# A change to a kernel

A Trainium2 kernel in raw Bass. Each change is traced through the code before it is run; then its result is given, and at the end why.

## The inputs

From the reference program:

~~~python
D_MODEL = 1024
BATCH = 1
SEQ = 1024
DEPTH = 1
D_MIX = D_MODEL
N_HEADS_A = 8
HEAD_DIM_A = 64
D_A = N_HEADS_A * HEAD_DIM_A
KV_RANK = 128
N_IDX_HEADS = 8
IDX_DIM = 32
TOPK_MAX = 256
Q_BLOCK = 128
N_POOL_GROUPS = 4
POOL_GROUP_DIM = 64
D_B = N_POOL_GROUPS * POOL_GROUP_DIM
POOL_WINDOWS = (2, 4, 8, 16)
D_C = D_MIX - D_A - D_B
CONV_WIDTH = 31
COL_Q = D_A
COL_KV = COL_Q + KV_RANK
COL_IQ = COL_KV + N_IDX_HEADS * IDX_DIM
COL_IK = COL_IQ + IDX_DIM
COL_IW = COL_IK + N_IDX_HEADS
COL_POOL = COL_IW + D_B
D_IN = COL_POOL + 2 * D_C
SPLIT_POINTS = (COL_Q, COL_KV, COL_IQ, COL_IK, COL_IW, COL_POOL)
N_EXPERTS = 16
N_EXPERT_GROUPS = 4
EXPERTS_PER_GROUP = N_EXPERTS // N_EXPERT_GROUPS
TOP_K = 2
D_EXPERT = 512
MOE_CHUNK = 2048
ALPHA = (2 * DEPTH) ** 0.25
BETA = (8 * DEPTH) ** -0.25
LN_EPS = 1e-5
kernel_name = "hymba_dsa_pool_conformer_groupmoe_deepnorm"
_drawn_inputs = setup_inputs
def setup_inputs(seed: int = 0) -> dict:
    key = jax.random.key(seed)
    ks = jax.random.split(key, 24)
    L = DEPTH
    nrm = lambda k, shape, s: jax.random.normal(k, shape, jnp.float32) * s
    return {
        "x": nrm(ks[0], (BATCH, SEQ, D_MODEL), 1.0),
        "w_in": nrm(ks[1], (L, D_MODEL, D_IN), D_MODEL ** -0.5),
        "kv_norm_g": 1.0 + nrm(ks[2], (L, KV_RANK), 0.02),
        "w_uk": nrm(ks[3], (L, N_HEADS_A, KV_RANK, HEAD_DIM_A), KV_RANK ** -0.5),
        "w_uv": nrm(ks[4], (L, N_HEADS_A, KV_RANK, HEAD_DIM_A), KV_RANK ** -0.5),
        "w_pool": nrm(ks[5], (L, N_POOL_GROUPS, POOL_GROUP_DIM, POOL_GROUP_DIM), POOL_GROUP_DIM ** -0.5),
        "pool_scale": 1.0 + nrm(ks[6], (L, D_B), 0.02),
        "conv_w": nrm(ks[7], (L, CONV_WIDTH, 1, D_C), CONV_WIDTH ** -0.5),
        "conv_b": nrm(ks[8], (L, D_C), 0.02),
        "conv_ln_g": 1.0 + nrm(ks[9], (L, D_C), 0.02),
        "conv_ln_b": nrm(ks[10], (L, D_C), 0.02),
        "w_o": nrm(ks[11], (L, D_MIX, D_MODEL), BETA * D_MIX ** -0.5),
        "ln1_g": 1.0 + nrm(ks[12], (L, D_MODEL), 0.02),
        "ln1_b": nrm(ks[13], (L, D_MODEL), 0.02),
        "router_w": nrm(ks[14], (D_MODEL, N_EXPERTS), D_MODEL ** -0.5),
        "router_bias": nrm(ks[15], (N_EXPERTS,), 0.01),
        "w_gate": nrm(ks[16], (L, N_EXPERTS, D_MODEL, D_EXPERT), D_MODEL ** -0.5),
        "w_up": nrm(ks[17], (L, N_EXPERTS, D_MODEL, D_EXPERT), D_MODEL ** -0.5),
        "w_down": nrm(ks[18], (L, N_EXPERTS, D_EXPERT, D_MODEL), BETA * D_EXPERT ** -0.5),
        "ln2_g": 1.0 + nrm(ks[19], (L, D_MODEL), 0.02),
        "ln2_b": nrm(ks[20], (L, D_MODEL), 0.02),
    }
def setup_inputs(seed=0):
    import zlib
    import numpy as np
    out = dict(_drawn_inputs(seed))
    spreads = {}
    factors = {'kv_norm_g': 8.0,
     'pool_scale': 12.993,
     'conv_b': 4.867,
     'conv_ln_g': 15.833,
     'conv_ln_b': 13.565,
     'ln2_g': 8.053,
     'ln2_b': 8.366}
    for name, (base, spread) in spreads.items():
        noise = np.random.default_rng([zlib.crc32(name.encode()), seed]).standard_normal(out[name].shape)
        drawn = base * np.exp(spread * noise) if base else spread * noise
        out[name] = __import__('jax').numpy.asarray(drawn.astype(out[name].dtype))
    for name, factor in factors.items():
        out[name] = (out[name] * factor).astype(out[name].dtype)
    return out
~~~

## The kernel

This version passes the check below. Parts that the changes do not touch are left out, as marked.

~~~python
from contextlib import ExitStack
import numpy as np
import concourse.bass as bass
from concourse import mybir
F32, F32R, I32, BF16 = mybir.dt.float32, mybir.dt.float32r, mybir.dt.int32, mybir.dt.bfloat16
ALU, ACT, AX = mybir.AluOpType, mybir.ActivationFunctionType, mybir.AxisListType
P = 128
S, D = 1024, 1024
NT, KT = S // P, D // P
HEADS, HD, RANK = 8, 64, 128
IHEADS, IDIM, TOPK = 8, 32, 256
FIRST_TOPK = TOPK // P
TAPS = 31
WINDOWS = (2, 4, 8, 16)
EXPERTS, GROUPS, PER_GROUP, DE = 16, 4, 4, 512
FT = DE // P
ALPHA = 2.0 ** 0.25
EPS = 1e-5
EPS2 = EPS / (ALPHA * ALPHA)
COL_KV, COL_IQ, COL_IK, COL_POOL, COL_CONV = 512, 640, 896, 936, 1192
TILES = 2 * S // P + EXPERTS - 1
MIN_TILES = 2 * S // P
BIG = 1e30
ROUNDS = 25
PAD_H, PAD_U = TAPS - 1, 16
KB = 1024
HALVES = [(0, 512), (512, 512)]
COLS = ([("ikw", COL_IK, HALVES)]
# ... lines 29 to 34 left out
UNITS = []
for _j, (_n, _c, _r) in enumerate(COLS):
    UNITS += [(_n, i, _j) for i in range(len(_r))]
    if _n == "iq1":
# ... lines 39 to 43 left out
PROJECTIONS = len(UNITS)
UNITS += [("key", i, None) for i in range(HEADS)] + [("val", i, None) for i in range(NT)]
BY_ACT = [n[:2] in ("kv", "ik", "iq", "ga", "po", "ms", "ke", "va") or n[0] == "q" for n, _, _ in UNITS]
BY_DVE = [n[:2] in ("iq", "a0", "a1", "iw", "mr") for n, _, _ in UNITS]
MIX_ORDER = [4, 5, 0, 1, 2, 3, 6, 7]
WIDTH = [(b + 1) * P for b in range(NT)]
AT = [sum(WIDTH[:b]) for b in range(NT)]
BLOCKS = [7, 6, 5, 4, 3, 2]
COLUMN = {b: i for i, b in enumerate(BLOCKS)}
COUNT_DVE, COUNT_ACT = [7, 6, 2], [5, 4, 3]
TAPS_FIRST = 8
TAPS_PE = 24
TAPS_EARLY = 18
TAPS_PER_ROUND = 4
IDX_PER_UNIT = 6
CHOICES = 7
IDX = ([(b, h) for hs in (range(4), range(4, IHEADS)) for b in BLOCKS[:2] for h in hs]
       + [(b, h) for b in BLOCKS[2:] for h in range(IHEADS)])
PAIRS = ([(0, 0), (0, 1), (3, 0), (0, 2), (3, 1), (0, 3), (3, 2), (1, 0), (3, 3), (1, 1), (2, 0), (1, 2), (2, 1), (1, 3),
          (2, 2), (2, 3)] + [(b, j) for b in range(4, NT) for j in range(HEADS // 2)])
PAIR_NO = {p: i for i, p in enumerate(PAIRS)}
SHORT_PAIRS = 16
def score_no(b, h):
    return 2 * PAIR_NO[b, h // 2] + h % 2
def groups(b):
    return [range(k, min(k + 2, b + 1)) for k in range(0, b + 1, 2)]
def last_pair(b):
    return max(p for p, x in enumerate(PAIRS) if x[0] == b)
def attention_steps():
    steps, ring, r_of = [], [], {}
    blocks = sorted(range(FIRST_TOPK, NT), key=lambda b: PAIR_NO[b, 0])
    choices = [("choose", b, k) for b in blocks for k in range(CHOICES)]
    waiting, ended = [], []
    def unit(*step, act, dve):
        r_of[step] = len(ring)
        steps.append((*step, len(ring)))
        ring.append((act, dve))
    def scores(p):
        b, j = PAIRS[p]
        while choices and any(x[1] == b for x in choices):
            steps.append(choices.pop(0))
        steps.append(("qk", b, j))
        for _ in range(min(4 if p < 2 else 2, len(choices))):
            steps.append(choices.pop(0))
    def product():
        b, j, n = waiting.pop(0)
        steps.append(("pv", b, j, n))
        if PAIR_NO[b, j] == last_pair(b) and n == len(groups(b)) - 1:
            ended.append(b)
    def exponentials(p):
        return [("exp", PAIRS[p][0], 2 * PAIRS[p][1] + h) for h in range(2)] if p < len(PAIRS) else []
    scores(0)
    scores(1)
    steps.extend(exponentials(0))
    steps.append(("conv0",))
    for i in range(2):
        for c in range(2):
            unit("pw", i, c, act=True, dve=False)
    ahead = 2
    for p, (b, j) in enumerate(PAIRS):
        while ahead < len(PAIRS) and ahead <= (p + 2 if p + 2 < SHORT_PAIRS else p + 1):
            scores(ahead)
            ahead += 1
        if p and p - 1 == last_pair(PAIRS[p - 1][0]):
            steps.append(("rl_set", PAIRS[p - 1][0]))
        while waiting:
            product()
        exps = exponentials(p + 1)
        for n in range(len(groups(b))):
            by_dve = b == NT - 1 and n == 3
            unit("pt", b, j, n, act=not by_dve, dve=by_dve)
            if n == 0 and ended:
                unit("rl", ended.pop(0), act=False, dve=True)
            if n and exps:
                steps.append(exps.pop(0))
            if len(waiting) == 2:
                product()
            waiting.append((b, j, n))
        steps.extend(exps)
        if p == len(PAIRS) - 2:
            for c in range(2):
                unit("cm", c, act=False, dve=True)
                steps.append(("csq", c))
    unit("cv", act=True, dve=False)
    steps.append(("rl_set", NT - 1))
    steps.append(("cr",))
    while waiting:
        product()
    for c in range(2):
        unit("cb", c, act=False, dve=True)
    unit("rl", ended.pop(0), act=False, dve=True)
    assert not choices and not ended
    return steps, [x for x, _ in ring], [x for _, x in ring], r_of
STEPS, RING_ACT, RING_DVE, RING_OF = attention_steps()
RING = {"pt", "rl", "pw", "cm", "cv", "cb"}
RL = [x[1] for x in STEPS if x[0] == "rl_set"]
RL_NO = {b: i for i, b in enumerate(RL)}
PT = [x for x in STEPS if x[0] == "pt"]
PT_NO = {x[1:4]: i for i, x in enumerate(PT)}
def seen(flags, k):
    return sum(flags[:k + 1])
def program(nc, a):
    ctx = ExitStack()
    with ctx:
        base = 16640
        def at(name, shape, dt, kb):
            return nc.alloc_sbuf_tensor_at(name, shape, dt, offset=base + int(kb * KB))
        def sem(name):
            return ctx.enter_context(nc.semaphore(name))
        CST, CC, SC, R1, R2, R3, END = 0, 13, 29, 47, 80, 116, 204
        ident = at("ident", [P, P], F32, CST)
        ones_rank = at("ones_rank", [P, P], F32, CST + 0.5)
        ones_conv = at("ones_conv", [P, P], F32, CST + 1)
        wuk = at("wuk", [P, HEADS, HD], F32, CST + 1.5)
        wuv = at("wuv", [P, HEADS, HD], F32, CST + 5.5)
        wpool = at("wpool", [P, 2, P], F32, CST + 9.5)
# ... lines 160 to 164 left out
        cT = at("cT", [P, S], F32, CC + 12)
        bias = at("bias", [P, sum(WIDTH)], F32, SC)
        iqT_hi = at("iqT_hi", [P, 2, 768], F32R, SC)
        x_tok = at("x_tok", [P, NT, D], F32, R1)
# ... lines 169 to 187 left out
        above = at("above", [P, S], F32, R2 + 16)
        tied = at("tied", [P, S], F32, R2 + 20)
        tie_no = at("tie_no", [P, S], F32, R2 + 24)
        qT = at("qT", [P, 4, S], F32, R2)
# ... lines 192 to 212 left out
        xb = at("xb", [P, 4, D], F32, R2)
        x1T = [at(f"x1T{i}", [P, 4, S], F32, kb) for i, kb in enumerate((128, 180))]
        raw = at("raw", [P, 6, 4 * DE], F32, SC)
        whi = at("whi", [P, 6, 4 * DE], F32R, 96)
# ... lines 217 to 243 left out
        RT = 160
# ... lines 245 to 276 left out
        ps = ctx.enter_context(nc.psum_tensor("ps", [P, 8, 512], F32))
        def pair(i):
            return ps[:, 2 * i:2 * i + 2, :].rearrange("p b n -> p (b n)")
# ... lines 280 to 282 left out
        def scores_at(u, width):
            return (ps[:, u % 4, :] if u < 2 * SHORT_PAIRS else pair(u % 2))[:, 0:width]
        def product_at(pair_no):
            return ps[:, 6 + pair_no % 2, 0:P]
        def probs_at(u):
            return probs[:, (u % 8) // 2, (u % 2) * 512:(u % 2) * 512 + 512] if u < 2 * SHORT_PAIRS else probs[:, u % 4, :]
        x1_d = nc.dram_tensor("x1_d", (P + S, D), F32, kind="Internal").ap()
        acc_d = nc.dram_tensor("acc_d", (P + S, D), F32, kind="Internal").ap()
        par_in, wuk_in, wuv_in, wpool_in = sem("par_in"), sem("wuk_in"), sem("wuv_in"), sem("wpool_in")
        x_in = [sem(f"x_in{i}") for i in range(NT)]
        w_in_s = [sem(f"w_in{i}") for i in range(2)]
        ident_set, zeros_set, dve_set = sem("ident_set"), sem("zeros_set"), sem("dve_set")
        x_tr, x_hi, x_lo, w_hi_s, w_lo_s = (sem(n) for n in ("x_tr", "x_hi", "x_lo", "w_hi_s", "w_lo_s"))
        unit_mm, unit_act, unit_dve = sem("unit_mm"), sem("unit_act"), sem("unit_dve")
        kv_sq, kv_rstd = sem("kv_sq"), sem("kv_rstd")
        ik_hi, ik_lo = sem("ik_hi"), sem("ik_lo")
        stack_in = [sem(f"stack_in{i}") for i in range(2)]
        idx_mm, idx_relu, idx_sum = sem("idx_mm"), sem("idx_relu"), sem("idx_sum")
        bound, masked_s, cand_set = sem("bound"), sem("masked_s"), sem("cand_set")
        counted_dve, counted_act, dve_chain = sem("counted_dve"), sem("counted_act"), sem("dve_chain")
        tri_set, pads_set, searched = sem("tri_set"), sem("pads_set"), sem("searched")
        diag_set, conv0_mm, conv0, conv1, conv1_mul, pooled, pool_chain = (
            sem(n) for n in ("diag_set", "conv0_mm", "conv0", "conv1", "conv1_mul", "pooled", "pool_chain"))
        conv0_rest, conv0_mul = sem("conv0_rest"), sem("conv0_mul")
        ring_mm, ring_act, ring_dve = sem("ring_mm"), sem("ring_act"), sem("ring_dve")
        qk_mm, masked_max, exped, rl_set = sem("qk_mm"), sem("masked_max"), sem("exped"), sem("rl_set")
        pv_mm, mixed = sem("pv_mm"), sem("mixed")
        conv_c, conv_sq, conv_n, conv_y = (sem(n) for n in ("conv_c", "conv_sq", "conv_n", "conv_y"))
        mix_hi_s, mix_lo_s = sem("mix_hi_s"), sem("mix_lo_s")
        wo_in = [sem(f"wo_in{i}") for i in range(4)]
        xr_in = [sem(f"xr_in{i}") for i in range(4)]
        ln_in, wo_hi_s, wo_lo_s, wo_mm = sem("ln_in"), sem("wo_hi_s"), sem("wo_lo_s"), sem("wo_mm")
        y1_set, stat, ln_sd, ln_scaled, x1_set = (sem(n) for n in ("y1_set", "stat", "ln_sd", "ln_scaled", "x1_set"))
        stat1, ln1_sd, ln1_gain = sem("stat1"), sem("ln1_sd"), sem("ln1_gain")
        x1_tr, x1T_set, x1_out = sem("x1_tr"), sem("x1T_set"), sem("x1_out")
        spare_rows, acc_out = sem("spare_rows"), sem("acc_out")
        route_in, lg_mm, aff_set = sem("route_in"), sem("lg_mm"), sem("aff_set")
        oh_set, m_tr, ntile_set = (sem(n) for n in ("oh_set", "m_tr", "ntile_set"))
        cum_mm, slotT_set, cmp_set, te_mm, s_tr = (sem(n) for n in ("cum_mm", "slotT_set", "cmp_set", "te_mm", "s_tr"))
        experts_set, places_set, rconst = sem("experts_set"), sem("places_set"), sem("rconst")
        hot_set, table_mm, table_set, idx0_set = (sem(n) for n in ("hot_set", "table_mm", "table_set", "idx0_set"))
        raw_in = [sem(f"raw_in{i}") for i in range(6)]
        idx_set, xg_in, xg_tr, xgT_hi_s, xgT_lo_s = (sem(n) for n in ("idx_set", "xg_in", "xg_tr", "xgT_hi_s", "xgT_lo_s"))
        gu_hi, gu_lo, dn_hi, dn_lo = (sem(n) for n in ("gu_hi", "gu_lo", "dn_hi", "dn_lo"))
        gu_used, dn_used = sem("gu_used"), sem("dn_used")
        silu_set, hid_set, h_tr, hT_hi_s, hT_lo_s = (sem(n) for n in ("silu_set", "hid_set", "h_tr", "hT_hi_s", "hT_lo_s"))
        y_set, idx_add_set, add_ready, y_out = (sem(n) for n in ("y_set", "idx_add_set", "add_ready", "y_out"))
# ... lines 330 to 333 left out
        def f32(t):
            return t.bitcast(F32)
        def three(pe, out, l_hi, l_lo, r_hi, r_lo, start, stop):
            pe.matmul(out, l_hi, r_hi, start=start, stop=False)
            pe.matmul(out, l_hi, r_lo, start=False, stop=False)
            return pe.matmul(out, l_lo, r_hi, start=False, stop=stop)
        def x1_tile(t):
            return xa[:, t, :] if t < 4 else xb[:, t - 4, :]
        N_UNITS = len(UNITS)
        def unit_bank(k):
            return ps[:, 4 + k % 4 if k < PROJECTIONS else (0, 1, 2, 7)[k % 4], :]
        POOL_UNITS = seen(BY_ACT, UNITS.index(("pool1", 1, [c[0] for c in COLS].index("pool1"))))
        LATER = [k for k, u in enumerate(UNITS) if u[0] == "gate0"][0]
        def plan():
            u = 0
            for k, (name, _, j) in enumerate(UNITS):
                n = 0 if k < LATER else IDX_PER_UNIT if j is not None else 1
                yield k, range(u, min(u + n, len(IDX)))
                u = min(u + n, len(IDX))
        PLAN = list(plan())
        LAST_IDX = max(i for i, p in enumerate(PLAN) if len(p[1]))
        block = ctx.enter_context(nc.Block())
        @block.sync
        def _(sp):
            def w_tile(j):
                if j >= 2:
                    sp.wait_ge(w_lo_s, j - 1)
                c = COLS[j][1]
                sp.dma_start(w_raw[:, j % 2], a["w_in"][0].rearrange("(k p) n -> p k n", p=P)[:, :, c:c + P]
                             ).then_inc(w_in_s[j % 2], 16)
# ... lines 364 to 386 left out
            def stack(i):
                for part in range(4):
                    rows = slice(part * IDIM, (part + 1) * IDIM)
                    src = iqT_hi if part < 2 else iqT_lo
                    for h4 in range(4):
                        sp.dma_start(f32(stack_iq[rows, 4 * i + h4, :]), f32(src[h4 * IDIM:(h4 + 1) * IDIM, i, :])
                                     ).then_inc(stack_in[i], 16)
# ... lines 394 to 427 left out
            def expert(t):
                return sp.value_load(expert_of[0:1, bass.ds(t, 1)], min_val=0, max_val=EXPERTS - 1)
            def gate_up(e, loaded):
                for n, (w, half) in enumerate((("w_gate", 0), ("w_up", 0), ("w_gate", 1), ("w_up", 1))):
                    if loaded is not None:
                        sp.wait_ge(gu_lo, loaded * 4 + (n + 1))
                    src = a[w][0].rearrange("e (p k) n -> e p (k n)", p=P)[
                        bass.ds(e, 1), :, half * 4 * DE:(half + 1) * 4 * DE]
                    sp.dma_start(raw[:, n, :], src.rearrange("e p n -> (e p) n")).then_inc(raw_in[n], 16)
            def down(e, loaded):
                for n in range(2):
                    if loaded is not None:
                        sp.wait_ge(dn_lo, loaded * 2 + (n + 1))
                    src = a["w_down"][0].rearrange("e (p k) n -> e p (k n)", p=P)[
                        bass.ds(e, 1), :, n * 4 * DE:(n + 1) * 4 * DE]
                    sp.dma_start(raw[:, 4 + n, :], src.rearrange("e p n -> (e p) n")).then_inc(raw_in[4 + n], 16)
            def if_fresh(t, load):
                fresh = sp.value_load(fresh_of[0:1, bass.ds(t, 1)], min_val=0, max_val=1)
                with sp.If(fresh == 1):
                    load(expert(t), sp.value_load(loads_of[0:1, bass.ds(t - 1, 1)], min_val=0, max_val=EXPERTS - 1))
# ... lines 448 to 468 left out
        def _(pe):
            pe.wait_ge(ident_set, 2)
            def bank_free(k):
                if k >= 4:
                    if seen(BY_ACT, k - 4):
                        pe.wait_ge(unit_act, seen(BY_ACT, k - 4))
                    if seen(BY_DVE, k - 4):
                        pe.wait_ge(unit_dve, seen(BY_DVE, k - 4))
# ... lines 477 to 547 left out
            def tap(w):
                if w == 0:
                    pe.wait_ge(unit_act, seen(BY_ACT, PROJECTIONS - 1))
                    pe.wait_ge(unit_dve, sum(BY_DVE))
                    pe.wait_ge(pads_set, 1)
                pe.wait_ge(diag_set, w // TAPS_PER_ROUND + 1)
                for c in range(2):
                    last = pe.matmul(ps[:, 4 + c, :], diag[:, w, :], hpad[:, 0, c * 512 + w:c * 512 + w + 512],
                                     start=w == 0, stop=w == TAPS_PE - 1)
                if w == TAPS_PE - 1:
                    last.then_inc(conv0_mm, 1)
# ... lines 559 to 566 left out
            for step in STEPS:
                kind = step[0]
                if kind in RING:
                    r = step[-1]
                    out = ps[:, 4 + r % 2, :]
                    if r < 2:
                        pe.wait_ge(conv0, 1)
                    if r >= 2:
                        if seen(RING_ACT, r - 2):
# ... lines 576 to 654 left out
            def projected(hf, t, i):
                k = MIX_ORDER[i]
                out = ps[:, t if hf == 0 else 4 + t % 4, :]
                return three(pe, out, mix_hi[:, k, t * P:(t + 1) * P], mix_lo[:, k, t * P:(t + 1) * P],
                             wo_hi[hf][:, k, :], wo_lo[hf][:, k, :], i == 0, i == KT - 1)
            def x1_transposes(t):
                pe.wait_ge(x1_set, t + 1)
                for half in range(2):
                    if t:
                        pe.wait_ge(x1T_set, 2 * t + half - 1)
                    for k in range(4):
                        kk = half * 4 + k
                        last = pe.transpose(ps[:, half, k * P:(k + 1) * P], x1_tile(t)[:, kk * P:(kk + 1) * P], ident[:])
                    last.then_inc(x1_tr, 1)
            def logits(t):
                pe.wait_ge(x1T_set, 2 * t + 2)
                for k in range(KT):
                    last = pe.matmul(ps[:, 2, t * 16:(t + 1) * 16], x1T[k // 4][:, k % 4, t * P:(t + 1) * P], rw[:, k, :],
                                     start=k == 0, stop=k == KT - 1)
                last.then_inc(lg_mm, 1)
# ... lines 675 to 719 left out
            def xgT(t):
                pe.wait_ge(xg_in, t * 16 + 16)
                for k in range(KT):
                    last = pe.transpose(pair(2)[:, k * P:(k + 1) * P], xg[:, k::KT], ident[:])
                last.then_inc(xg_tr, 1)
            def loads(t):
                return pe.value_load(loads_of[0:1, bass.ds(t, 1)], min_val=0, max_val=EXPERTS - 1)
            def gate_up(t, loaded):
                pe.wait_ge(xgT_lo_s, t + 1)
                for n in range(4):
                    out = ps[:, n % 2, :]
                    pe.wait_ge(gu_lo, loaded * 4 + (n + 1))
                    for k in range(4):
                        kk = 4 * (n // 2) + k
                        last = three(pe, out, xgT_hi[:, kk, :], xgT_lo[:, kk, :], whi[:, n, k * DE:(k + 1) * DE],
                                     wlo[:, n, k * DE:(k + 1) * DE], kk == 0, kk == KT - 1)
                    last.then_inc(gu_used, 1)
# ... lines 737 to 750 left out
            def hidT(t):
                pe.wait_ge(hid_set, t + 1)
                for f in range(FT):
                    last = pe.transpose(ps[:, 6, f * P:(f + 1) * P], hid[:, f::FT], ident[:])
                last.then_inc(h_tr, 1)
# ... lines 756 to 761 left out
            def tile(t):
                gate_up(t, loads(t))
                xgT(t + 1)
                down(t - 1, loads(t - 1))
                hidT(t)
# ... lines 767 to 772 left out
        def _(act):
            def w_split(j):
                act.wait_ge(w_in_s[j % 2], 16 * (j // 2 + 1))
                if j >= 2:
                    act.wait_ge(unit_mm, max(k for k, u in enumerate(UNITS) if u[2] == j - 2) + 1)
                act.copy(w_hi[:, j % 2], w_raw[:, j % 2]).then_inc(w_hi_s, 1)
            for g in range(2 * NT):
# ... lines 780 to 785 left out
            def unit(k):
# ... lines 787 to 805 left out
                elif name == "ms":
                    act.activation(rstd_kv[:], src[:, 0:NT], ACT.Sqrt, bias=eps).then_inc(unit_act, 1)
                elif name == "key":
                    half, j = divmod(i, 4)
                    act.activation(keyT[:, j, half * 512:(half + 1) * 512], src, ACT.Copy, scale=HD ** -0.5
                                   ).then_inc(unit_act, 1)
                elif name == "val":
                    act.copy(value[:, i, :], src).then_inc(unit_act, 1)
                elif name[:4] == "gate":
                    if name == "gate0" and i == 0:
                        act.wait_ge(unit_mm, UNITS.index(("iwT", 1, None)) + 1)
                        act.wait_ge(ik_lo, 1)
                    act.activation(sig[:, int(name[4]), tok], src, ACT.Sigmoid).then_inc(unit_act, 1)
                elif name[:4] == "pool":
                    if name == "pool0" and i == 0:
                        act.wait_ge(unit_dve, seen(BY_DVE, UNITS.index(("mr", 1, None))))
                    act.copy(uT[:, int(name[4]), PAD_U + t0:PAD_U + t0 + n], src).then_inc(unit_act, 1)
                elif name[0] == "q":
                    act.copy(qT[:, int(name[1]), tok], src).then_inc(unit_act, 1)
            def index(u):
                b, h = IDX[u]
                act.wait_ge(idx_mm, u + 1)
                if u >= 2:
                    act.wait_ge(idx_sum, u - 1)
                act.activation(relu[:, u % 2, 0:WIDTH[b]], pair(u % 2)[:, 0:WIDTH[b]], ACT.Relu).then_inc(idx_relu, 1)
            def item(k, between):
                _, i, j = UNITS[k]
                if j is not None and i == 0 and j + 1 < len(COLS):
                    w_split(j + 1)
                for u in between:
                    index(u)
                unit(k)
# ... lines 838 to 840 left out
            def count(r):
                act.wait_ge(cand_set, r + 1)
                for i, b in enumerate(COUNT_ACT):
                    c = COLUMN[b]
                    if r + i:
                        act.wait_ge(counted_act, len(COUNT_ACT) * r + i)
                    act.activation(junk_act[:, 0:WIDTH[b]], bias[:, AT[b]:AT[b] + WIDTH[b]], ACT.Sign,
                                   bias=cands[r % 2][:, c:c + 1], scale=-1.0, accum_out=res[:, c:c + 1]
                                   ).then_inc(counted_act, 1)
            act.wait_ge(masked_s, len(BLOCKS))
            for r in range(ROUNDS):
                count(r)
                for _ in range(1 if rest and rest[0][0] < PROJECTIONS else 2):
                    if rest:
                        item(*rest.pop(0))
            for p in rest:
                item(*p)
            for step in STEPS:
                kind = step[0]
                if kind in RING:
                    r = step[-1]
                    src = ps[:, 4 + r % 2, :]
                    if not RING_ACT[r]:
                        continue
                    act.wait_ge(ring_mm, r + 1)
                if kind == "conv0":
                    act.wait_ge(conv0_mm, 1)
                    act.activation(conv[:, 0, :], pair(2), ACT.Identity, bias=convb[:, 0:1]).then_inc(conv0, 1)
                elif kind == "exp":
                    _, b, h = step
                    u = score_no(b, h)
                    c = b * HEADS + h
                    act.wait_ge(masked_max, u + 1)
                    row = probs_at(u)[:, 0:WIDTH[b]]
                    act.activation(row, row, ACT.Exp,
                                   bias=negmax[:, c:c + 1], scale=-1.0, accum_out=rowsum[:, c:c + 1]).then_inc(exped, 1)
                elif kind == "pt":
                    _, b, j, n, r = step
                    no = PT_NO[b, j, n]
                    if no >= 3:
                        act.wait_ge(pv_mm, no - 2)
                    w = 2 * P * len(groups(b)[n])
                    act.copy(pT[:, no % 3, 0:w], src[:, 0:w]).then_inc(ring_act, 1)
                elif kind == "pv" and step[3] == len(groups(step[1])) - 1:
                    _, b, j, n = step
                    act.wait_ge(pv_mm, PT_NO[b, j, n] + 1)
                    act.copy(mix[:, j, b * P:(b + 1) * P], product_at(PAIR_NO[b, j])).then_inc(mixed, 1)
                elif kind == "pw":
                    _, i, c, r = step
                    act.activation(mix[:, 4 + i, c * 512:(c + 1) * 512], src, ACT.Copy, scale=pscale[:, i:i + 1]
                                   ).then_inc(ring_act, 1)
                elif kind == "csq":
# ... lines 893 to 897 left out
                elif kind == "cv":
                    act.activation(crstd[:], src[:, 0:NT], ACT.Sqrt, bias=eps).then_inc(ring_act, 1)
            act.wait_ge(ring_mm, len(RING_ACT))
            act.wait_ge(ring_act, sum(RING_ACT))
            for n in range(2 * KT):
                k = MIX_ORDER[n % KT]
                if n < KT:
# ... lines 905 to 907 left out
                    if k == 6:
                        act.wait_ge(conv_n, 3)
                        for i in range(2):
                            act.activation(mix[:, 6 + i, :], conv[:, i, :], ACT.Silu, bias=cvb[:, i:i + 1],
                                           scale=cvg[:, i:i + 1]).then_inc(conv_y, 1)
                        act.wait_ge(conv_y, 2)
                    act.copy(mix_hi[:, k, :], mix[:, k, :]).then_inc(mix_hi_s, 1)
# ... lines 915 to 920 left out
            def x1T_copy(t):
                for half in range(2):
                    act.wait_ge(x1_tr, 2 * t + half + 1)
                    act.copy(x1T[half][:, :, t * P:(t + 1) * P],
                             ps[:, half, :].rearrange("p (k n) -> p k n", k=4)).then_inc(x1T_set, 1)
            def norm(n, x, floor):
                act.wait_ge(stat, 3 * n + 3)
                if n:
                    act.wait_ge(ln_unit, n)
                act.activation(rstd, mv[:, 1:2], ACT.Sqrt, bias=floor).then_inc(ln_sd, 1)
                act.wait_ge(ln_shift, n + 1)
                act.activation(x, x, ACT.Identity, bias=shift, scale=rstd).then_inc(ln_unit, 1)
            for t in range(NT):
                if t >= 2:
                    x1T_copy(t - 2)
                act.wait_ge(stat1, 3 * t + 3)
                act.activation(sd1[:, t:t + 1], mv1[:, t, 1:2], ACT.Sqrt, bias=eps).then_inc(ln1_sd, 1)
            for t in range(NT - 2, NT):
                x1T_copy(t)
# ... lines 940 to 942 left out
            def split(t, pieces, loaded):
                for n in pieces:
                    act.wait_ge(raw_in[n], loaded * 16 + 16)
                    if not (isinstance(t, int) and t == 0):
                        if n < 4:
                            act.wait_ge(gu_used, t * 4 + (n - 3))
                        else:
                            act.wait_ge(dn_used, t * 2 + (n - 5))
                    act.copy(whi[:, n, :], raw[:, n, :]).then_inc(gu_hi if n < 4 else dn_hi, 1)
            def split_new(t, pieces):
                fresh = act.value_load(fresh_of[0:1, bass.ds(t, 1)], min_val=0, max_val=1)
                with act.If(fresh == 1):
                    split(t, pieces, act.value_load(loads_of[0:1, bass.ds(t, 1)], min_val=0, max_val=EXPERTS - 1))
            def x_hi_part(t):
                act.wait_ge(xg_tr, t + 1)
                if not (isinstance(t, int) and t == 0):
                    act.wait_ge(gu_used, t * 4)
                act.copy(xgT_hi[:].rearrange("p k n -> p (k n)"), pair(2)).then_inc(xgT_hi_s, 1)
            def gated(t):
                act.wait_ge(gu_used, t * 4 + 4)
                if not (isinstance(t, int) and t == 0):
                    act.wait_ge(hid_set, t)
                act.activation(silu[:], ps[:, 0, :], ACT.Silu).then_inc(silu_set, 1)
            def h_hi_part(t):
                act.wait_ge(h_tr, t + 1)
                act.copy(hT_hi[:].rearrange("p f n -> p (f n)"), ps[:, 6, :]).then_inc(hT_hi_s, 1)
            def y_part(t):
                act.wait_ge(dn_used, t * 2 + 2)
                if not (isinstance(t, int) and t == 0):
                    act.wait_ge(y_out, t * 16)
                act.copy(ysb[:], pair(1)).then_inc(y_set, 1)
# ... lines 974 to 983 left out
            def tile(t):
                split_new(t + 1, range(3))
                gated(t)
                x_hi_part(t + 1)
                split_new(t + 1, [3])
                y_part(t - 1)
                h_hi_part(t)
                split_new(t, (4, 5))
# ... lines 992 to 1002 left out
        def _(dve):
            own = [0]
            def link(ins):
                own[0] += 1
                ins.then_inc(dve_chain, 1)
                dve.wait_ge(dve_chain, own[0])
# ... lines 1009 to 1022 left out
            def w_split(j):
                dve.wait_ge(w_hi_s, j + 1)
                dve.tensor_tensor(w_lo[:, j % 2], w_raw[:, j % 2], f32(w_hi[:, j % 2]), ALU.subtract).then_inc(w_lo_s, 1)
# ... lines 1026 to 1034 left out
            def unit(k):
                name, i, j = UNITS[k]
                if name == "ms":
                    dve.wait_ge(unit_act, seen(BY_ACT, k))
                    dve.reciprocal(rstd_kv[:], rstd_kv[:]).then_inc(kv_rstd, 1)
                if name == "ikw" and i == 1:
                    dve.wait_ge(ik_hi, 1)
                    dve.tensor_tensor(ikT_lo[0:IDIM, :], iT[0:IDIM, :], f32(ikT_hi[0:IDIM, :]), ALU.subtract
# ... lines 1043 to 1060 left out
                elif name[0] == "a":
# ... lines 1062 to 1064 left out
                    dve.wait_ge(unit_mm, k + 1)
                    dve.wait_ge(unit_act, seen(BY_ACT, [q for q, u in enumerate(UNITS) if u[0] == "gate1"][1]))
                    dve.tensor_tensor(hpad[:, ti, PAD_H + t0:PAD_H + t0 + n], src, sig[:, ti, t0:t0 + n], ALU.mult
                                      ).then_inc(unit_dve, 1)
            def index(u):
                b, h = IDX[u]
                acc, r = bias[:, AT[b]:AT[b] + WIDTH[b]], relu[:, u % 2, 0:WIDTH[b]]
                dve.wait_ge(idx_relu, u + 1)
                if h == 0:
# ... lines 1074 to 1083 left out
            def item(k, between):
                _, i, j = UNITS[k]
                if j is not None and i == 0 and j + 1 < len(COLS):
                    w_split(j + 1)
                for u in between:
                    index(u)
                unit(k)
# ... lines 1091 to 1094 left out
            for b in BLOCKS:
                c = COLUMN[b]
                dve.memset(thr[:, c:c + 1], float(WIDTH[b] - (TOPK if b in COUNT_DVE else 2 * TOPK)))
            dve.tensor_copy(unit_diag, ident[:])
            dve.memset(spot, 0.0)
# ... lines 1100 to 1103 left out
            for r in range(ROUNDS):
                step, now, then = 2.0 ** -r, cands[r % 2], cands[(r + 1) % 2]
                dve.tensor_scalar(floor, spot, -step / 2 if r + 1 < ROUNDS else -step, None, ALU.add)
                for i, b in enumerate(COUNT_DVE):
                    c = COLUMN[b]
                    if i:
                        dve.wait_ge(counted_dve, len(COUNT_DVE) * r + i)
                    dve.tensor_scalar(junk_dve[:, 0:WIDTH[b]], bias[:, AT[b]:AT[b] + WIDTH[b]], now[:, c:c + 1], 0.0,
                                      ALU.is_lt, ALU.add, accum_out=res[:, c:c + 1]).then_inc(counted_dve, 1)
                if rest:
# ... lines 1114 to 1118 left out
                    dve.tensor_tensor(diag[:, taps:taps + n, :], unit_diag.unsqueeze(1).to_broadcast([P, n, P]),
                                      convw[:, taps:taps + n].unsqueeze(2).to_broadcast([P, n, P]), ALU.mult
                                      ).then_inc(diag_set, 1)
                    taps += n
                dve.wait_ge(counted_dve, len(COUNT_DVE) * (r + 1))
                dve.wait_ge(counted_act, len(COUNT_ACT) * (r + 1))
                link(dve.tensor_tensor(passed, res, thr, ALU.is_le))
                if r + 1 < ROUNDS:
                    link(dve.scalar_tensor_tensor(spot, passed, step, floor, ALU.mult, ALU.add))
                    dve.tensor_tensor(then, spot, top_score, ALU.mult).then_inc(cand_set, 1)
                    dve.wait_ge(cand_set, r + 2)
            dve.scalar_tensor_tensor(low, passed, 2.0 ** (1 - ROUNDS), floor, ALU.mult, ALU.add).then_inc(searched, 1)
            dve.wait_ge(searched, 1)
            link(dve.scalar_tensor_tensor(hi, low, 2.0 ** (1 - ROUNDS), top_score, ALU.add, ALU.mult))
            link(dve.tensor_tensor(lo, low, top_score, ALU.mult))
            assert not rest and taps == TAPS_PE
            def choose(b, k):
                c, w = COLUMN[b], WIDTH[b]
                x = bias[:, AT[b]:AT[b] + w]
                A, T, N = above[:, 0:w], tied[:, 0:w], tie_no[:, 0:w]
                if k == 0:
                    link(dve.tensor_scalar(A, x, hi[:, c:c + 1], 0.0, ALU.is_gt, ALU.add, accum_out=need[:, c:c + 1]))
                elif k == 1:
                    link(dve.tensor_scalar(need[:, c:c + 1], need[:, c:c + 1], -1.0, float(TOPK), ALU.mult, ALU.add))
                elif k == 2:
                    link(dve.scalar_tensor_tensor(T, x, lo[:, c:c + 1], A, ALU.is_ge, ALU.subtract))
                elif k == 3:
                    link(dve.tensor_tensor_scan(N, T, T, 0.0, ALU.add, ALU.max))
                elif k == 4:
                    link(dve.scalar_tensor_tensor(T, N, need[:, c:c + 1], T, ALU.is_le, ALU.mult))
                elif k == 5:
                    link(dve.scalar_tensor_tensor(T, T, -1.0, A, ALU.add, ALU.add))
                elif k == 6:
                    link(dve.tensor_scalar(x, T, BIG, None, ALU.mult))
            for step in STEPS:
                kind = step[0]
                if kind in RING:
                    r = step[-1]
                    src = ps[:, 4 + r % 2, :]
                    if not RING_DVE[r]:
                        continue
                    dve.wait_ge(ring_mm, r + 1)
                if kind == "choose":
                    choose(step[1], step[2])
                elif kind == "qk":
                    _, b, j = step
                    for h in (2 * j, 2 * j + 1):
                        col = b * HEADS + h
                        u = score_no(b, h)
                        dve.wait_ge(qk_mm, u + 1)
                        if u == 0:
                            dve.wait_ge(tri_set, 3)
                            dve.wait_ge(pooled, 4)
                        if u == 4:
                            dve.wait_ge(ring_mm, RING_OF["pw", 1, 1] + 1)
                        if u >= 8:
                            if u < 2 * SHORT_PAIRS:
                                bb, jj = PAIRS[u // 2 - 4]
                            elif u < 2 * SHORT_PAIRS + 4:
                                bb, jj = PAIRS[SHORT_PAIRS - 4 + u - 2 * SHORT_PAIRS]
                            else:
                                bb, jj = PAIRS[u // 2 - 2]
                            dve.wait_ge(ring_mm, RING_OF["pt", bb, jj, len(groups(bb)) - 1] + 1)
                        dve.tensor_tensor_reduce(out=probs_at(u)[:, 0:WIDTH[b]], in0=scores_at(u, WIDTH[b]),
                                                 in1=bias[:, AT[b]:AT[b] + WIDTH[b]], scale=-1.0, scalar=3.0e38,
                                                 op0=ALU.add, op1=ALU.min, accum_out=negmax[:, col:col + 1]
                                                 ).then_inc(masked_max, 1)
                elif kind == "pt":
                    _, b, j, n, r = step
                    no = PT_NO[b, j, n]
                    dve.wait_ge(pv_mm, no - 2)
                    w = 2 * P * len(groups(b)[n])
# ... lines 1191 to 1218 left out
            def wo_split(n):
                k = MIX_ORDER[n % KT]
                if n < KT:
                    dve.wait_ge(mix_hi_s, n + 1)
                    dve.tensor_tensor(mix_lo[:, k, :], mix[:, k, :], f32(mix_hi[:, k, :]), ALU.subtract
                                      ).then_inc(mix_lo_s, 1)
                dve.wait_ge(wo_hi_s, n + 1)
                dve.tensor_tensor(wo_lo[n // KT][:, k, :], wo_raw[:, n % 4], f32(wo_hi[n // KT][:, k, :]), ALU.subtract
                                  ).then_inc(wo_lo_s, 1)
            def first_norm(t):
                x, mean, sd = x1_tile(t), mv1[:, t, 0:1], sd1[:, t:t + 1]
                for c in range(2):
                    dve.bn_stats(stats[:, c, :], x[:, c * 512:(c + 1) * 512]).then_inc(stat1, 1)
                dve.wait_ge(stat1, 3 * t + 2)
                dve.bn_aggr(mv1[:, t, :], stats).then_inc(stat1, 1)
                dve.wait_ge(stat1, 3 * t + 3)
                dve.scalar_tensor_tensor(x, x, mean, ln_g[:], ALU.subtract, ALU.mult).then_inc(ln1_gain, 1)
                dve.wait_ge(ln1_sd, t + 1)
                link(dve.reciprocal(sd, sd))
                dve.wait_ge(ln1_gain, t + 1)
                dve.scalar_tensor_tensor(x, x, sd, ln_b[:], ALU.mult, ALU.add).then_inc(x1_set, 1)
            def norm_stats(n, x, meanwhile):
                for c in range(2):
                    dve.bn_stats(stats[:, c, :], x[:, c * 512:(c + 1) * 512]).then_inc(stat, 1)
                dve.wait_ge(stat, 3 * n + 2)
                dve.bn_aggr(mv, stats).then_inc(stat, 1)
                dve.wait_ge(stat, 3 * n + 3)
                if meanwhile:
                    norm_gain(*meanwhile)
                dve.wait_ge(ln_sd, n + 1)
                link(dve.reciprocal(rstd, rstd))
                dve.scalar_tensor_tensor(shift, mv[:, 0:1], -1.0, rstd, ALU.mult, ALU.mult).then_inc(ln_shift, 1)
                dve.wait_ge(ln_shift, n + 1)
            def norm_gain(n, x, g):
                dve.wait_ge(ln_unit, n + 1)
                dve.tensor_tensor(x, x, g, ALU.mult).then_inc(ln_scaled, 1)
# ... lines 1255 to 1283 left out
            def first_best(values, weights, scratch, onehot, n):
                wide = [P, NT, n]
                link(dve.tensor_reduce(top, values, AX.X, ALU.max))
                link(dve.tensor_tensor(scratch, values, top.unsqueeze(2).to_broadcast(wide), ALU.is_equal))
                link(dve.tensor_tensor(scratch, scratch, weights.unsqueeze(1).to_broadcast(wide), ALU.mult))
                link(dve.tensor_reduce(top, scratch, AX.X, ALU.max))
                link(dve.tensor_tensor(onehot, scratch, top.unsqueeze(2).to_broadcast(wide), ALU.is_equal))
            first_best(gs3, w4, gv3, fg3, GROUPS)
            link(dve.tensor_scalar(first_g, first_g, BIG, -BIG, ALU.mult, ALU.add))
            link(dve.tensor_tensor(masked.rearrange("p (n c) -> p n c", c=PER_GROUP), s4,
                                   first_g.unsqueeze(2).to_broadcast([P, NT * GROUPS, PER_GROUP]), ALU.add))
# ... lines 1295 to 1355 left out
            def split(pieces, loaded):
                for n in pieces:
                    if n < 4:
                        dve.wait_ge(gu_hi, loaded * 4 + (n + 1))
                    else:
                        dve.wait_ge(dn_hi, loaded * 2 + (n - 3))
                    dve.tensor_tensor(wlo[:, n, :], raw[:, n, :], f32(whi[:, n, :]), ALU.subtract
                                      ).then_inc(gu_lo if n < 4 else dn_lo, 1)
            def split_new(t, pieces):
                fresh = dve.value_load(fresh_of[0:1, bass.ds(t, 1)], min_val=0, max_val=1)
                with dve.If(fresh == 1):
                    split(pieces, dve.value_load(loads_of[0:1, bass.ds(t, 1)], min_val=0, max_val=EXPERTS - 1))
            def x_lo_part(t):
                dve.wait_ge(xgT_hi_s, t + 1)
                dve.tensor_tensor(xgT_lo[:].rearrange("p k n -> p (k n)"), pair(2),
                                  f32(xgT_hi[:]).rearrange("p k n -> p (k n)"), ALU.subtract).then_inc(xgT_lo_s, 1)
            def hidden(t):
                dve.wait_ge(silu_set, t + 1)
                if not (isinstance(t, int) and t == 0):
                    dve.wait_ge(h_tr, t)
                dve.scalar_tensor_tensor(hid[:], silu[:], slot_gate[:, bass.ds(t, 1)], ps[:, 1, :], ALU.mult, ALU.mult
                                         ).then_inc(hid_set, 1)
            def h_lo_part(t):
                dve.wait_ge(hT_hi_s, t + 1)
                dve.tensor_tensor(hT_lo[:].rearrange("p f n -> p (f n)"), ps[:, 6, :],
                                  f32(hT_hi[:]).rearrange("p f n -> p (f n)"), ALU.subtract).then_inc(hT_lo_s, 1)
# ... lines 1382 to 1390 left out
            def tile(t):
                split_new(t + 1, range(3))
                hidden(t)
                x_lo_part(t + 1)
                split_new(t + 1, [3])
                h_lo_part(t)
                split_new(t, (4, 5))
# ... lines 1398 to 1407 left out
        def _(pool):
# ... lines 1409 to 1413 left out
            pool.wait_ge(stack_in[1], 16 * 16)
            pool.memset(bias[:, 0:AT[2]], 0.0).then_inc(tri_set, 1)
            pool.wait_ge(tri_set, 1)
            for b in range(FIRST_TOPK):
                diag = bias[:, AT[b] + b * P:AT[b] + (b + 1) * P]
                pool.affine_select(diag, diag, [[-1, P]], ALU.is_ge, -BIG, 0, 1).then_inc(tri_set, 1)
            for i, b in enumerate(BLOCKS):
                diag = bias[:, AT[b] + b * P:AT[b] + (b + 1) * P]
# ... lines 1422 to 1428 left out
            def link(ins):
                own[0] += 1
                ins.then_inc(pool_chain, 1)
                pool.wait_ge(pool_chain, own[0])
            def tap(w):
                src, by = hpad[:, 1, w:w + S], convw[:, TAPS + w:TAPS + w + 1]
                if w == 0:
                    pool.tensor_scalar(conv[:, 1, :], src, by, convb[:, 1:2], ALU.mult, ALU.add).then_inc(conv1, 1)
                else:
                    pool.wait_ge(conv1, w)
                    pool.tensor_scalar(tapped[:], src, by, None, ALU.mult).then_inc(conv1_mul, 1)
                    pool.wait_ge(conv1_mul, w)
                    pool.tensor_tensor(conv[:, 1, :], conv[:, 1, :], tapped[:], ALU.add).then_inc(conv1, 1)
# ... lines 1442 to 1463 left out
            for w in range(TAPS_FIRST, TAPS):
                tap(w)
            pool.wait_ge(conv0, 1)
            pool.wait_ge(conv1, TAPS)
            for n, w in enumerate(range(TAPS_PE, TAPS)):
# ... lines 1469 to 1494 left out
            def fetch(t):
                pool.wait_ge(xg_tr, t)
                pool.tensor_copy(idx_now[:], slot_token[:, bass.ds(t, 1)]).then_inc(idx_set, 1)
                pool.wait_ge(x1_out, 16 * NT)
                pool.wait_ge(idx_set, t)
                pool.indirect_dma_start(xg[:], None, x1_d, bass.IndirectOffsetOnAxis(ap=idx_now[:], axis=0)
                                        ).then_inc(xg_in, 16)
            def add_rows(t):
                if isinstance(t, int) and t == 0:
                    pool.wait_ge(acc_out, 16 * NT)
                else:
                    pool.wait_ge(y_out, t * 16)
                pool.tensor_copy(idx_add[:], slot_token[:, bass.ds(t, 1)]).then_inc(idx_add_set, 1)
                pool.wait_ge(idx_add_set, t + 1)
                pool.wait_ge(y_set, t + 1)
                pool.sem_inc(add_ready, 1)
                pool.indirect_dma_start(acc_d, bass.IndirectOffsetOnAxis(ap=idx_add[:], axis=0), ysb[:], None,
                                        compute_op=ALU.add).then_inc(y_out, 16)
# ... lines 1513 to 1523 left out
            def add_b(t):
                pool.wait_ge(ln_scaled, t + 1)
                pool.tensor_tensor(x1_tile(t), x1_tile(t), ln2_b[:], ALU.add).then_inc(fin_done, 1)
            for t in range(NT):
                add_b(t)
_INS = ["x", "w_in", "kv_norm_g", "w_uk", "w_uv", "w_pool", "pool_scale", "conv_w", "conv_b", "conv_ln_g",
        "conv_ln_b", "w_o", "ln1_g", "ln1_b", "router_w", "router_bias", "w_gate", "w_up", "w_down", "ln2_g", "ln2_b"]
def kernel(**inputs):
    import concourse.bacc as bacc
    from concourse.bass_utils import run_bass_kernel_spmd
    nc = bacc.Bacc("TRN2", target_bir_lowering=False, num_devices=1)
    arrays, a = {}, {}
    for name in _INS:
        array = np.ascontiguousarray(inputs[name])
        arrays[f"in_{name}"] = array
        a[name] = nc.dram_tensor(f"in_{name}", array.shape, mybir.dt.from_np(array.dtype), kind="ExternalInput").ap()
    a["out"] = nc.dram_tensor("out_0", (1, S, D), F32, kind="ExternalOutput").ap()
    program(nc, a)
    return run_bass_kernel_spmd(nc, [arrays], core_ids=[0]).results[0]["out_0"]
~~~

## The check

Each version is built for the chip and then run in the instruction-level simulator with its race detector on. The run must end, and the outputs must be finite and agree with the reference within bounds. A version can fail by a data race, a semaphore race, a deadlock, NaN or inf, wrong values, a read of memory that it has not written, or a refusal by the build. The simulator fills memory that was never written with NaN and refuses most reads of bytes that still belong to an earlier tile. The race detector takes semaphore waits and drains, with what follows from them, as order. Queue order serves between TensorE's matmuls and transposes, except in the row-tile case below; on another engine it does not order a compute instruction's write after an earlier compute instruction's read, whatever the distance. It also counts as data races, when nothing orders them, two engines on one PSUM bank and 32-partition quadrant, reads included; two matmuls from different row tiles of one tiling mode into one bank and quadrant; and two Pool instructions in which different Q7 cores both read or both write the same 16 partitions, the cores being counted from each operand's start partition. A wait on an engine's compute instruction covers its earlier compute instructions. Most reads of SBUF or PSUM bytes last written under another tensor's name are refused, padding included.

## Change 1, to the kernel above

~~~diff
--- before.py
+++ after.py
@@ -135,6 +135,7 @@
     assert not choices and not ended
     return steps, [x for x, _ in ring], [x for _, x in ring], r_of
 STEPS, RING_ACT, RING_DVE, RING_OF = attention_steps()
+CHOSEN = {b: i for i, b in enumerate(sorted(range(FIRST_TOPK, NT), key=lambda b: PAIR_NO[b, 0]))}
 RING = {"pt", "rl", "pw", "cm", "cv", "cb"}
 RL = [x[1] for x in STEPS if x[0] == "rl_set"]
 RL_NO = {b: i for i, b in enumerate(RL)}
@@ -305,6 +306,7 @@
             sem(n) for n in ("diag_set", "conv0_mm", "conv0", "conv1", "conv1_mul", "pooled", "pool_chain"))
         conv0_rest, conv0_mul = sem("conv0_rest"), sem("conv0_mul")
         ring_mm, ring_act, ring_dve = sem("ring_mm"), sem("ring_act"), sem("ring_dve")
+        picked, chosen = sem("picked"), sem("chosen")
         qk_mm, masked_max, exped, rl_set = sem("qk_mm"), sem("masked_max"), sem("exped"), sem("rl_set")
         pv_mm, mixed = sem("pv_mm"), sem("mixed")
         conv_c, conv_sq, conv_n, conv_y = (sem(n) for n in ("conv_c", "conv_sq", "conv_n", "conv_y"))
@@ -863,7 +865,11 @@
                     if not RING_ACT[r]:
                         continue
                     act.wait_ge(ring_mm, r + 1)
-                if kind == "conv0":
+                if kind == "choose" and step[2] == CHOICES - 1:
+                    b, w = step[1], WIDTH[step[1]]
+                    act.wait_ge(picked, CHOSEN[b] + 1)
+                    act.activation(bias[:, AT[b]:AT[b] + w], tied[:, 0:w], ACT.Copy, scale=BIG).then_inc(chosen, 1)
+                elif kind == "conv0":
                     act.wait_ge(conv0_mm, 1)
                     act.activation(conv[:, 0, :], pair(2), ACT.Identity, bias=convb[:, 0:1]).then_inc(conv0, 1)
                 elif kind == "exp":
@@ -1137,19 +1143,21 @@
                 x = bias[:, AT[b]:AT[b] + w]
                 A, T, N = above[:, 0:w], tied[:, 0:w], tie_no[:, 0:w]
                 if k == 0:
+                    if CHOSEN[b]:
+                        dve.wait_ge(picked, CHOSEN[b])
                     link(dve.tensor_scalar(A, x, hi[:, c:c + 1], 0.0, ALU.is_gt, ALU.add, accum_out=need[:, c:c + 1]))
                 elif k == 1:
                     link(dve.tensor_scalar(need[:, c:c + 1], need[:, c:c + 1], -1.0, float(TOPK), ALU.mult, ALU.add))
                 elif k == 2:
+                    if CHOSEN[b]:
+                        dve.wait_ge(chosen, CHOSEN[b])
                     link(dve.scalar_tensor_tensor(T, x, lo[:, c:c + 1], A, ALU.is_ge, ALU.subtract))
                 elif k == 3:
                     link(dve.tensor_tensor_scan(N, T, T, 0.0, ALU.add, ALU.max))
                 elif k == 4:
                     link(dve.scalar_tensor_tensor(T, N, need[:, c:c + 1], T, ALU.is_le, ALU.mult))
                 elif k == 5:
-                    link(dve.scalar_tensor_tensor(T, T, -1.0, A, ALU.add, ALU.add))
-                elif k == 6:
-                    link(dve.tensor_scalar(x, T, BIG, None, ALU.mult))
+                    dve.scalar_tensor_tensor(T, T, -1.0, A, ALU.add, ALU.add).then_inc(picked, 1)
             for step in STEPS:
                 kind = step[0]
                 if kind in RING:
@@ -1158,7 +1166,7 @@
                     if not RING_DVE[r]:
                         continue
                     dve.wait_ge(ring_mm, r + 1)
-                if kind == "choose":
+                if kind == "choose" and step[2] < CHOICES - 1:
                     choose(step[1], step[2])
                 elif kind == "qk":
                     _, b, j = step
@@ -1166,6 +1174,8 @@
                         col = b * HEADS + h
                         u = score_no(b, h)
                         dve.wait_ge(qk_mm, u + 1)
+                        if b >= FIRST_TOPK and h == 0:
+                            dve.wait_ge(chosen, CHOSEN[b] + 1)
                         if u == 0:
                             dve.wait_ge(tri_set, 3)
                             dve.wait_ge(pooled, 4)
~~~

### Trace

1. The hunks in diff order.
   - Module level: `CHOSEN` numbers blocks 2 to 7 in the order of `PAIR_NO[b, 0]`.
   - Semaphores: `picked` and `chosen` are added.
   - Scalar engine loop: at step `("choose", b, 6)` it waits `picked`, reads `tied[:, 0:w]`, writes `bias[:, AT[b]:AT[b] + w]`, and increments `chosen`.
   - `choose` on the Vector engine: waits are added at k = 0 (`picked`) and k = 2 (`chosen`). At k = 5 the `link` becomes an increment of `picked`, and k = 6 is removed.
   - Vector engine step loop: `choose` is called only for k below 6.
   - Vector engine `qk`: before the first head of a block from 2 up it waits `chosen`.

2. `CHOSEN` by hand. `PAIRS` puts (3, 0) at index 2, (2, 0) at 10, then (4, 0) at 16, (5, 0) at 20, (6, 0) at 24 and (7, 0) at 28. So `CHOSEN` is {3: 0, 2: 1, 4: 2, 5: 3, 6: 4, 7: 5}. `attention_steps` builds `choices` from the same sorted list, seven per block and popped in order. The n-th increment of each semaphore therefore belongs to the block with `CHOSEN` = n - 1.

3. First trip, block 3. After `qk` (0, 0) come k = 0 to 3; after `qk` (0, 1) come k = 4, 5, 6 and then k = 0 of block 2. `CHOSEN[3]` is 0, so k = 0 and k = 2 add no wait. k = 5 takes `picked` to 1. The Scalar engine waits `picked` >= 1, writes 512 columns and takes `chosen` to 1. The Vector engine's `qk` (3, 0) waits `chosen` >= 1 before reading that part of `bias`. Heads 2 to 7 of the block come later on the same queue, behind that wait.

4. Can block 2 overwrite what block 3 still uses? Its k = 0 writes `above`, last read by block 3's k = 5. Block 3's k = 5 is no longer linked, but k = 0 waits `picked` >= 1, its completion. k = 2 writes `tied`, which the Scalar engine reads; it waits `chosen` >= 1, the completion of that read. `tie_no` is written at k = 3 after the previous block's linked k = 4. `need` uses another column for each block. The single scratch set is covered on each reuse.

5. Is the Scalar engine's write of `bias` ordered after all readers of those bytes? The Vector engine reads `x` at k = 0 and k = 2 in linked instructions ahead of k = 5, so `picked` covers them. The count passes read `bias` on the Vector engine for blocks 7, 6, 2 and on the Scalar engine for 5, 4, 3. Queue order alone would not serve for the Scalar engine's own reads. However, the Vector engine waited `counted_act` >= 3 * (r + 1) each round, to 75, before `searched` and every choice. The wait on `picked` carries that order across. Slices of different blocks are disjoint, since `AT` is a running sum of widths.

6. Middle and last trips. For block 4, k = 0 waits `picked` >= 2, k = 2 waits `chosen` >= 2, the Scalar engine waits `picked` >= 3, and `qk` (4, 0) waits `chosen` >= 3. For block 7 these are 5, 5, 6 and 6. The (n + 1)-th `picked` increment cannot happen before `chosen` = n. Each semaphore has one incrementing engine and at most one increment pending, so no wait has two possible sources.

7. Does the new handshake close a cycle? The Scalar engine's k = 6 waits for a Vector step earlier in `STEPS`, and the Vector `qk` waits for a Scalar step earlier in `STEPS`. The new edges all run forward in that list. The sharp place is `conv0`: on the Scalar queue `choose` (3, 6) now stands before it, and the Vector engine's `qk` (0, 1) stands before k = 5. That needs `qk_mm` >= 4. The printed Vector wait for u = 2, 3 has no ring term, as the `pw` wait starts at u = 4. The `pw` steps that wait `conv0` follow `qk` (0, 1) in `STEPS`. `qk` (0, 0) also needs `pooled` >= 4, which `conv0` already depended on through `exp` (0, 0). PE's own waits at `qk` are left out; nothing printed points back to `conv0`.

8. Later blocks: 8 choices go after the first two scores and two after each further one, so the 42 end at scores for pair 18, well ahead of (7, 0) at pair 28. Each block's k = 6 precedes its first `qk`. A Scalar `exp` or `pt` before such a step waits on `masked_max`, `ring_mm` or `pv_mm` from earlier steps. This closes the deadlock question as far as the printed waits reach.

9. Fall-through. On the Scalar side, `choose` with k below 6 meets no other printed branch, and `step[3]` is evaluated only for `pv`. On the Vector side k = 6 falls past the first test; `qk` and `pt` do not match, and the remaining branches are left out. `link` counts stay consistent, since `own[0]` moves only when `dve_chain` is incremented.

10. Values and legality. k = 5 gives T - 1 + A, which is 0 for a kept key and -1 otherwise. Copy with `scale=BIG` gives 0 or -1e30, as the removed `tensor_scalar` did. The Trainium skill's ScalarE page gives func(scale * in + bias) in fp32 with an immediate scale, so no precision is lost. Both operands are SBUF fp32 with 128 partitions and equal width; the kernel already uses Copy with a float scale for `keyT`. `tied` is written under that name before the read, and `bias` keeps its name.

11. Who takes over the bytes of `tied`, 100 to 104 KiB? `whi` at 96 is a later tenant, written in the expert phase, after the Scalar engine's own projections and norms. Its writer is the Scalar engine, with `gu_used` and raw-load chains far behind `chosen` = 6, which the Vector engine waits at `qk` (7, 0). Allocation lines 192 to 212 are left out, so another tenant of that region cannot be ruled out from print. A tenant waiting only on a Vector step between the end of block 7's choices and `qk` (7, 0) would be the exposed case. No such tenant is printed.

12. Semaphore count: the printed list is under the 256 on the core, of which some are reserved, so two more likely fit.

13. Weighing. The riskiest new access is the Scalar read of `tied` against the next block's rewrite at k = 2, closed by `dve.wait_ge(chosen, CHOSEN[b])`. The matching read of the new `bias` is closed by `dve.wait_ge(chosen, CHOSEN[b] + 1)`. No printed line yields a race, a cycle or a changed value; what remains is the unseen tenancy of step 11. The version is expected to pass.

Verdict before the run: it passes the check (chance of passing: 88 in 100).

### Result

The version passed the check. It also gave the right result on a Trainium2 chip.

## Why change 1 passed

A near version failed with a data race:

~~~text
RaceCondition: Single-core race (core 0)
WRITE(above_80) without proper synchronization with prior op READ(above_80) which is DVE instruction #346, but this WRITE is only synchronized with DVE instructions through #345.
Prior Instruction I-6148 : DVE TensorScalarPtr wait:S[dve_chain]>=65 out=[dt.float32@tied_81_set:[[1024, 128], [1, 512]]] in=[dt.float32@tied_81_set:[[1024, 128], [1, 512]], -1, dt.float32@above_80_set:[[1024, 128], [1, 512]]] op0=AluOpType.add reverse0=False op1=AluOpType.add reverse1=False apply_transpose=False is_tensor_scalar_addr=False is_scalar_tensor_tensor=True is_tensor_tensor_scan=False negate_second_output=False  update:S[picked]++1
[cut]
~~~

From that version to this one:

~~~diff
--- before.py
+++ after.py
@@ -1144,4 +1144,6 @@
                 A, T, N = above[:, 0:w], tied[:, 0:w], tie_no[:, 0:w]
                 if k == 0:
+                    if CHOSEN[b]:
+                        dve.wait_ge(picked, CHOSEN[b])
                     link(dve.tensor_scalar(A, x, hi[:, c:c + 1], 0.0, ALU.is_gt, ALU.add, accum_out=need[:, c:c + 1]))
                 elif k == 1:
~~~

The place that the near version breaks is the reuse of the one scratch set by consecutive blocks. In this change k = 5, `dve.scalar_tensor_tensor(T, T, -1.0, A, ALU.add, ALU.add)`, is no longer passed to `link`, so `dve_chain` no longer covers its read of `above`. The next block's k = 0 writes `above` from the same engine. In the kernel before the change the `link` around k = 5 protected it, as did the linked k = 6 behind it.

Here `dve.wait_ge(picked, CHOSEN[b])` takes over: k = 5 is what increments `picked`. The near version lacks exactly that wait. Its message names the prior read, an instruction with `update:S[picked]++1` that waits `S[dve_chain]>=65`, reads `above_80` and covers 512 columns, which is block 3. The later write was ordered only through #345, one short of #346. The message cuts off the writer, but k = 0 is the only printed write of `above`, the missing wait stands right in front of it, and block 2 is the next block after block 3. The later `chosen` wait at k = 2 comes too late for it.

The rule is the check's: outside TensorE, queue order does not order a compute instruction's write after an earlier compute instruction's read. The Scalar engine's read of `tied` holds by its own wait on `picked`, and the handoffs back to the Vector engine hold by `chosen`: at k = 2 before `tied` is rewritten, and at `qk` before the new `bias` is read.

The trace in hindsight. The forecast was right, for the real cause. Step 4 decided it: it noted that k = 5 "is no longer linked" and that k = 0 waits `picked` >= 1, the line whose absence made the near version fail. Step 13 ranked the `tied` handoff riskiest; the near run shows the `above` handoff breaking, while the `tied` wait's removal is not run.

Step 11 is false in one point: `whi` is written "with `gu_used` and raw-load chains". When `t` is the integer 0, `split` skips `gu_used` and waits only `raw_in`.

Step 7 rested on PE waits left out, step 9 on left-out Vector branches, and step 11 on unseen tenants. The simulator pass settles these doubts for the checker, and the chip run gave the right result.

To carry over. When a chained instruction outside TensorE is moved off the chain so that it signals another semaphore, find the next same-engine write to each buffer it reads and check that it stands behind a wait that covers the moved instruction, such as one on the new semaphore, or an explicit drain, since this check does not accept queue order there.
